# A change to a kernel

A Trainium2 kernel in Tile. Each change is traced through the code before it is run; then its result is given, and at the end why.

## The inputs

From the reference program:

~~~python
D_MODEL = 2048
BATCH = 1
SEQ = 256
DEPTH = 2
CHUNK = 64
Q_BLOCK = 128
CONV_DIM = D_MODEL
CONV_WIDTH = 31
N_HEADS = 16
QK_NOPE = 128
QK_ROPE = 64
QK_HEAD = QK_NOPE + QK_ROPE
V_HEAD = 128
MLA_DIM = N_HEADS * V_HEAD
Q_LORA = 512
KV_LORA = 512
ROPE_THETA = 10000.0
EPS = 1e-6
IN_SIZES = (CONV_DIM, CONV_DIM, CONV_DIM, Q_LORA, KV_LORA, QK_ROPE, MLA_DIM, D_MODEL, D_MODEL)
IN_DIM = 3 * CONV_DIM + Q_LORA + KV_LORA + QK_ROPE + MLA_DIM + 2 * D_MODEL
kernel_name = "hybrid_conformer_mla_gated_merge"
_drawn_inputs = setup_inputs
def setup_inputs(seed: int = 0) -> dict:
    key = jax.random.key(seed)
    ks = jax.random.split(key, 24)
    f32 = jnp.float32
    def nrm(k, shape, scale):
        return jax.random.normal(k, shape, f32) * scale
    def gain(k, shape):
        return 1.0 + 0.02 * jax.random.normal(k, shape, f32)
    x = jax.random.normal(ks[0], (BATCH, SEQ, D_MODEL), f32)
    offsets = jax.random.randint(ks[1], (BATCH, 1), 0, 1024, dtype=jnp.int32)
    positions = offsets + jnp.arange(SEQ, dtype=jnp.int32)[None, :]
    return {
        "x": x,
        "positions": positions,
        "norm_g": gain(ks[2], (DEPTH, D_MODEL)),
        "w_in": nrm(ks[3], (DEPTH, D_MODEL, IN_DIM), D_MODEL ** -0.5),
        "conv_w": nrm(ks[4], (DEPTH, CONV_WIDTH, CONV_DIM), CONV_WIDTH ** -0.5),
        "conv_b": nrm(ks[5], (DEPTH, CONV_DIM), 0.02),
        "conv_ln_g": gain(ks[6], (DEPTH, CONV_DIM)),
        "conv_ln_b": nrm(ks[7], (DEPTH, CONV_DIM), 0.02),
        "q_a_g": gain(ks[8], (DEPTH, Q_LORA)),
        "w_uq": nrm(ks[9], (DEPTH, Q_LORA, N_HEADS * QK_HEAD), Q_LORA ** -0.5),
        "kv_a_g": gain(ks[10], (DEPTH, KV_LORA)),
        "w_ukv": nrm(ks[11], (DEPTH, KV_LORA, N_HEADS * (QK_NOPE + V_HEAD)), KV_LORA ** -0.5),
        "q_norm_g": gain(ks[12], (DEPTH, QK_HEAD)),
        "k_norm_g": gain(ks[13], (DEPTH, QK_HEAD)),
        "w_proj_conv": nrm(ks[14], (DEPTH, CONV_DIM, D_MODEL), CONV_DIM ** -0.5),
        "w_proj_mla": nrm(ks[15], (DEPTH, MLA_DIM, D_MODEL), MLA_DIM ** -0.5),
        "w_out": nrm(ks[16], (DEPTH, D_MODEL, D_MODEL), D_MODEL ** -0.5),
    }
def setup_inputs(seed=0):
    import zlib
    import numpy as np
    out = dict(_drawn_inputs(seed))
    spreads = {}
    factors = {'norm_g': 6.338,
     'conv_b': 4.653,
     'conv_ln_g': 8.0,
     'conv_ln_b': 8.0,
     'q_a_g': 8.0,
     'kv_a_g': 8.0,
     'q_norm_g': 8.0,
     'k_norm_g': 8.0}
    for name, (base, spread) in spreads.items():
        noise = np.random.default_rng([zlib.crc32(name.encode()), seed]).standard_normal(out[name].shape)
        drawn = base * np.exp(spread * noise) if base else spread * noise
        out[name] = __import__('jax').numpy.asarray(drawn.astype(out[name].dtype))
    for name, factor in factors.items():
        out[name] = (out[name] * factor).astype(out[name].dtype)
    return out
~~~

## The kernel

This version passes the check below.

~~~python
from collections import deque
from contextlib import ExitStack
import numpy as np
import concourse.bass as bass
import concourse.tile as tile
from concourse import mybir
from concourse._compat import with_exitstack
from concourse.masks import make_identity
F32 = mybir.dt.float32
F32R = mybir.dt.float32r
I32 = mybir.dt.int32
AF = mybir.ActivationFunctionType
ALU = mybir.AluOpType
AX = mybir.AxisListType
PSUM = bass.MemoryType.PSUM
P = 128
T = 2
SEQ = 256
D = 2048
NCT = D // P
DEPTH = 2
CONV_W = 31
PAD = CONV_W - 1
N_HEADS = 16
NOPE = 128
ROPE = 64
HALF = ROPE // 2
QK = NOPE + ROPE
VH = 128
LORA = 512
DOWN = 2 * LORA + ROPE
NPAIR = N_HEADS // 2
CHUNK = 64
EPS = 1e-6
MASKED = -3.0e38
RSQRT_SEED = float(0x5F3759DF)
O_A, O_GLU, O_CGATE = 0, D, 2 * D
O_DOWN = 3 * D
O_MGATE = O_DOWN + DOWN
O_GCONV = O_MGATE + D
O_GMLA = O_GCONV + D
DOWN_BLOCKS = ((0, 384), (384, 384), (768, 320))
C_CB, C_LG, C_LB, C_QG, C_KG, C_CW = 0, 16, 32, 48, 49, 50
C_N = C_CW + NCT * CONV_W
R_QA, R_KVA, R_QR, R_KR, R_N = 0, LORA, 2 * LORA, 2 * LORA + ROPE, 2 * LORA + 2 * ROPE
KG = 4
KS = 2
N_WARM = 9
SUMS_AFTER = 2
REVOLUTION_PIECES = 6
def revolution_pieces():
    from fractions import Fraction
    pi = Fraction(
        "3.14159265358979323846264338327950288419716939937510582097494459230781640628620899"
    )
    rest, out = 1 / (2 * pi), []
    for i in range(REVOLUTION_PIECES):
        unit = Fraction(1, 1 << (12 * (i + 1)))
        n = int(rest / unit)
        out.append(float(n * unit))
        rest -= n * unit
    return out
def blocks_of_layer():
    s = {"win": [], "wuq": [], "wukv": [], "wpc": [], "wpm": [], "wo": []}
    for _, n in DOWN_BLOCKS:
        s["win"].append(n)
    s["win"] += [512] * 24
    s["wuq"] = [2 * QK] * NPAIR
    s["wukv"] = [2 * (NOPE + VH)] * NPAIR
    for w in ("wpc", "wpm", "wo"):
        s[w] = [512] * 4
    return s
@with_exitstack
def trunk(ctx: ExitStack, tc: tile.TileContext, xT, x, g_in, pos, win, wuq, wukv, wpc, wpm, wo, cst, rows, invf, out):
    nc = tc.nc
    pool = lambda name, bufs, **kw: ctx.enter_context(tc.tile_pool(name=name, bufs=bufs, **kw))
    const = pool("const", 1)
    layer_c = pool("layer_c", 1)
    raw_p = pool("raw", 3)
    split_p = pool("split", 3)
    big = pool("big", 6)
    uv_p = pool("uv", 9)
    work = pool("work", 1)
    work2 = pool("work2", 2)
    wide_p = pool("wide", 4)
    small = pool("small", 2)
    dram = pool("dram", 1, space=bass.MemoryType.DRAM)
    acc_p = pool("acc", 4, space=PSUM)
    tp_p = pool("tp", 2, space=PSUM)
    s_p = pool("s", 1, space=PSUM)
    x1_dram = dram.tile([T, P, D], F32, name="x1_dram")
    streams = {"win": (win, 16), "wuq": (wuq, 4), "wukv": (wukv, 4), "wpc": (wpc, 16), "wpm": (wpm, 16), "wo": (wo, 16)}
    taken = {}
    pieces, splits = [], []
    def plan(layer, stream):
        ap, nk = streams[stream]
        i, at = taken.get((layer, stream), (0, 0))
        n = blocks_of_layer()[stream][i]
        mine = []
        for g in range(nk // KG):
            size = P * KG * n
            pieces.append((ap[layer, at : at + size].rearrange("(p k c) -> p k c", p=P, k=KG), n))
            at += size
            for h in range(KG // KS):
                splits.append((len(pieces) - 1, h, n))
                mine.append(len(splits) - 1)
        taken[layer, stream] = (i + 1, at)
        return nk, n, mine
    plans = []
    for l in range(DEPTH):
        order = [("down", i, "win") for i in range(len(DOWN_BLOCKS))] + [("glu", 0, "win")]
        for b in range(NPAIR):
            order += [("uq", b, "wuq"), ("ukv", b, "wukv")]
            if b + 1 < 8:
                order.append(("glu", b + 1, "win"))
        for kind, s in (("mgate", "win"), ("gmla", "win"), ("pmla", "wpm"), ("gconv", "win"), ("cgate", "win"), ("pconv", "wpc"), ("wout", "wo")):
            order += [(kind, i, s) for i in range(4)]
        plans.append([(k, i, plan(l, s)) for k, i, s in order])
    loaded, done = {}, {}
    LOAD_AHEAD, SPLIT_AHEAD = 2, 2
    SPLIT_SOONER = 100
    def load(i):
        if i >= len(pieces) or i in loaded:
            return
        ap, n = pieces[i]
        t = raw_p.tile([P, KG, n], F32, tag="raw", name=f"raw{i}")
        step = KS if i == 0 else KG
        for k in range(0, KG, step):
            if i == 0:
                load_x(k // step)
            nc.sync.dma_start(t[:, k : k + step, :], ap[:, k : k + step, :])
        loaded[i] = t
    def split(i):
        if i >= len(splits) or i in done:
            return
        piece, h, n = splits[i]
        load(piece)
        r = loaded[piece][:, h * KS : (h + 1) * KS, :]
        hi = split_p.tile([P, KS, n], F32R, tag="hi", name=f"hi{i}")
        lo = split_p.tile([P, KS, n], F32R, tag="lo", name=f"lo{i}")
        with tc.high_priority(offset=SPLIT_SOONER):
            nc.scalar.copy(hi, r)
            nc.vector.tensor_sub(lo, r, hi.bitcast(F32))
        done[i] = hi, lo
        for a in range(1, LOAD_AHEAD + 1):
            load(piece + a)
    attn, fill = deque(), deque()
    budget = {"fill": 0.0, "rate": 0.0}
    def background():
        if attn:
            attn.popleft()()
        budget["fill"] = min(budget["fill"] + budget["rate"], 4.0)
        while fill and budget["fill"] > 0:
            cost, f = fill.popleft()
            budget["fill"] -= cost
            f()
    def drain(q):
        while q:
            f = q.popleft()
            (f[1] if isinstance(f, tuple) else f)()
    def product(planned, stat, evacuate):
        nk, n, mine = planned
        pts = [acc_p.tile([P, 512], F32, tag="acc", name=f"acc{mine[0]}_{t}") for t in range(T)]
        for j, i in enumerate(mine):
            for a in range(SPLIT_AHEAD + 1):
                split(i + a)
            hi, lo = done[i]
            for t in range(T):
                for kk in range(KS):
                    k = j * KS + kk
                    sh, sl = stat(k, t)
                    first, last = k == 0, k == nk - 1
                    nc.tensor.matmul(pts[t][:, :n], sh, hi[:, kk, :], start=first, stop=False)
                    nc.tensor.matmul(pts[t][:, :n], sh, lo[:, kk, :], start=False, stop=False)
                    nc.tensor.matmul(pts[t][:, :n], sl, hi[:, kk, :], start=False, stop=last)
            if j < len(mine) - 1:
                background()
        for t in range(T):
            evacuate(t, pts[t][:, :n])
        background()
    def stat_of(hi, lo):
        return lambda k, t: (hi[:, k, t * P : (t + 1) * P], lo[:, k, t * P : (t + 1) * P])
    def rsqrt(y, ms):
        shape = list(ms.shape)
        t = (wide_p if shape[-1] > 8 else work).tile(shape, F32, tag="w" if shape[-1] > 8 else f"rsq{shape[-1]}", name="rsq_t")
        yi, ti = y.bitcast(I32), t.bitcast(I32)
        nc.vector.tensor_scalar(ti, ms.bitcast(I32), 1, None, op0=ALU.logical_shift_right)
        nc.vector.tensor_scalar(yi, ti, -1.0, RSQRT_SEED, op0=ALU.mult, op1=ALU.add)
        for _ in range(3):
            nc.vector.tensor_mul(t, y, y)
            nc.vector.scalar_tensor_tensor(t, t, -0.5, ms, op0=ALU.mult, op1=ALU.mult)
            nc.vector.scalar_tensor_tensor(y, t, 1.5, y, op0=ALU.add, op1=ALU.mult)
    def rms_factor(out_ap, sums, n):
        ms = small.tile(list(sums.shape), F32, tag=f"ms{sums.shape[-1]}", name="ms")
        nc.vector.tensor_scalar(ms, sums, 1.0 / n, EPS, op0=ALU.mult, op1=ALU.add)
        rsqrt(out_ap, ms)
    ident = const.tile([P, P], F32, name="ident")
    make_identity(nc, ident)
    ones = const.tile([P, P], F32, name="ones")
    nc.vector.memset(ones, 1.0 / D)
    cos2 = const.tile([P, T, 2, HALF], F32, name="cos2")
    sin2 = const.tile([P, T, 2, HALF], F32, name="sin2")
    zeros = work.tile([P, 512], F32R, tag="junk", name="zeros")
    nc.vector.memset(zeros.bitcast(F32), 0.0)
    nc.scalar.copy(sin2[:, 0, 0, :], ones[:, :HALF])
    warm = tp_p.tile([P, 512], F32, tag="tp", name="warm")
    for i in range(N_WARM):
        nc.tensor.matmul(warm, zeros[:, :P], zeros, start=i == 0, stop=i == N_WARM - 1)
    gains = const.tile([P, DEPTH, NCT], F32, name="gains")
    nc.sync.dma_start(gains, g_in)
    x_in = big.tile([P, NCT, SEQ], F32, tag="big", name="x_in")
    x_chunks = [(0, 2), (2, 4), (4, 8), (8, 12), (12, 16)]
    def load_x(i):
        a, b = x_chunks[i]
        nc.sync.dma_start(x_in[:, a:b, :], xT[:, a:b, :])
    def rope_tables():
        n = T * HALF
        invf_t = const.tile([P, HALF], F32, name="invf_t")
        nc.gpsimd.dma_start(invf_t, invf.partition_broadcast(P))
        pos_t = const.tile([P, T], I32, name="pos_t")
        nc.gpsimd.dma_start(pos_t, pos)
        posf = const.tile([P, T], F32, name="posf")
        nc.vector.tensor_copy(posf, pos_t)
        ang = const.tile([P, T, HALF], F32, name="ang")
        for t in range(T):
            nc.vector.tensor_scalar(ang[:, t, :], invf_t, posf[:, t : t + 1], None, op0=ALU.mult)
        ah = const.tile([P, T, HALF], F32R, name="ang_hi")
        nc.vector.tensor_copy(ah, ang)
        al = const.tile([P, T, HALF], F32, name="ang_lo")
        nc.vector.tensor_sub(al, ang, ah.bitcast(F32))
        turn = const.tile([P, T, HALF], F32, name="turn")
        whole = const.tile([P, T, HALF], F32, name="whole")
        frac = const.tile([P, T, HALF], F32, name="frac")
        big_half = 1.5 * 2.0**23
        def reduce_to(dst, src, scale):
            nc.vector.tensor_scalar(whole, src, scale, big_half, op0=ALU.mult, op1=ALU.add)
            nc.vector.tensor_scalar(whole, whole, -big_half, None, op0=ALU.add)
            nc.vector.scalar_tensor_tensor(dst, src, scale, whole, op0=ALU.mult, op1=ALU.subtract)
        first = True
        for piece in revolution_pieces():
            for a in (ah.bitcast(F32), al):
                reduce_to(turn if first else frac, a, piece)
                if not first:
                    nc.vector.tensor_add(turn, turn, frac)
                first = False
        for dst, shift in ((sin2, 0.0), (cos2, 0.25)):
            nc.vector.tensor_scalar(frac, turn, shift, None, op0=ALU.add)
            reduce_to(ang, frac, 1.0)
            for h in range(2):
                nc.scalar.activation(dst[:, :, h, :], ang, AF.Sin, scale=2.0 * np.pi)
    rinv_x = const.tile([P, T], F32, name="rinv_x")
    ss_x = const.tile([P, T, 4], F32, name="ss_x")
    def sum_x():
        tot = small.tile([P, T], F32, tag="totx", name="totx")
        nc.vector.reduce_sum(tot, ss_x, axis=AX.X)
        rms_factor(rinv_x, tot, D)
    h_hi = big.tile([P, NCT, SEQ], F32R, tag="big", name="h_hi")
    h_lo = big.tile([P, NCT, SEQ], F32R, tag="big", name="h_lo")
    load(0)
    for i in range(2, len(x_chunks)):
        load_x(i)
        if i < len(x_chunks) - 1:
            load(i - 1)
    consts = []
    for l in range(DEPTH):
        c = const.tile([P, C_N], F32, name=f"cst{l}")
        consts.append(c)
    for c in range(NCT):
        g = gains[:, 0, c : c + 1]
        nc.scalar.activation(h_hi[:, c, :], x_in[:, c, :], AF.Copy, scale=g)
        nc.vector.scalar_tensor_tensor(
            h_lo[:, c, :], x_in[:, c, :], g, h_hi[:, c, :].bitcast(F32), op0=ALU.mult, op1=ALU.subtract
        )
    def first_sums(t, c):
        xt = wide_p.tile([P, 512], F32, tag="w", name="xres")
        nc.sync.dma_start(xt, x[t, :, c * 512 : (c + 1) * 512])
        junk = work.tile([P, 512], F32, tag="junk", name="junk")
        nc.scalar.activation(junk, xt, AF.Square, accum_out=ss_x[:, t, c : c + 1])
    for l in range(DEPTH):
        last_layer = l == DEPTH - 1
        C = consts[l]
        col = lambda base, i=0, C=C: C[:, base + i : base + i + 1]
        planned = plans[l]
        down_row = big.tile([P, T * DOWN + R_N], F32, tag="big", name=f"down{l}")
        down = down_row[:, : T * DOWN].rearrange("p (t n) -> p t n", t=T)
        row = down_row[:, T * DOWN :]
        nc.sync.dma_start(row, rows[l].partition_broadcast(P))
        nc.sync.dma_start(C, cst[l])
        qkc = big.tile([P, 2, 8, SEQ], F32R, tag="big", name=f"qkc{l}")
        ss_d = small.tile([P, 3, T], F32, tag="ss_d", name="ss_d")
        r_d = small.tile([P, 2, T], F32, tag="r_d", name="r_d")
        kpe = layer_c.tile([P, T, ROPE], F32, tag="kpe", name="kpe")
        ccq = layer_c.tile([P, T, ROPE], F32, tag="ccq", name="ccq")
        ssq_t = layer_c.tile([P, T, ROPE], F32, tag="ssq_t", name="ssq_t")
        gqk = layer_c.tile([P, 1], F32, tag="gqk", name="gqk")
        def down_evac(i, t, ps, down=down):
            at, n = DOWN_BLOCKS[i]
            nc.scalar.activation(down[:, t, at : at + n], ps, AF.Copy, scale=rinv_x[:, t : t + 1])
        def down_after(down=down, qkc=qkc, ss_d=ss_d, r_d=r_d, kpe=kpe, ccq=ccq, ssq_t=ssq_t, gqk=gqk, row=row, C=C):
            for t in range(T):
                for i, (a, n) in enumerate(((0, LORA), (LORA, LORA), (2 * LORA, ROPE))):
                    junk = work.tile([P, 512], F32, tag="junk", name="junk")
                    nc.scalar.activation(junk[:, :n], down[:, t, a : a + n], AF.Square, accum_out=ss_d[:, i, t : t + 1])
            rms_factor(r_d.rearrange("p a t -> p (a t)"), ss_d[:, 0:2, :].rearrange("p a t -> p (a t)"), LORA)
            for i in range(2):
                for t in range(T):
                    d = down[:, t, i * LORA : (i + 1) * LORA]
                    nc.vector.scalar_tensor_tensor(
                        d, d, r_d[:, i, t : t + 1], row[:, i * LORA : (i + 1) * LORA], op0=ALU.mult, op1=ALU.mult
                    )
            for c in range(0, 8, 2):
                tp = tp_p.tile([P, 2, SEQ], F32, tag="tp", name="tp_d")
                for j in range(2):
                    for t in range(T):
                        nc.tensor.transpose(
                            tp[:, j, t * P : (t + 1) * P], down[:, t, (c + j) * P : (c + j + 1) * P], ident
                        )
                nc.scalar.copy(qkc[:, 0, c : c + 2, :], tp)
                nc.vector.tensor_sub(qkc[:, 1, c : c + 2, :], tp, qkc[:, 0, c : c + 2, :].bitcast(F32))
            def gained(dst, table, base):
                g = row[:, base : base + ROPE].unsqueeze(1).broadcast_to([P, T, ROPE])
                nc.vector.tensor_mul(dst, table.rearrange("p t h d -> p t (h d)"), g)
            gained(ccq, cos2, R_KR)
            gained(ssq_t, sin2, R_KR)
            ka = work.tile([P, T, ROPE], F32, tag="qa", name="ka")
            kb = work.tile([P, T, ROPE], F32, tag="qb", name="kb")
            kp = down[:, :, 2 * LORA :]
            nc.vector.tensor_mul(ka, kp, ccq)
            nc.vector.tensor_mul(kb, kp, ssq_t)
            nc.vector.tensor_sub(kpe[:, :, :HALF], ka[:, :, :HALF], kb[:, :, HALF:])
            nc.vector.tensor_add(kpe[:, :, HALF:], kb[:, :, :HALF], ka[:, :, HALF:])
            gained(ccq, cos2, R_QR)
            gained(ssq_t, sin2, R_QR)
            nc.vector.tensor_mul(gqk, C[:, C_QG : C_QG + 1], C[:, C_KG : C_KG + 1])
        qk_t = big.tile([P, 14 * SEQ], F32R, tag="big", name=f"qk_t{l}")
        nope_t = qk_t[:, : 8 * SEQ].rearrange("p (i h s) -> p i h s", i=4, h=2)
        rope_t = qk_t[:, 8 * SEQ : 12 * SEQ].rearrange("p (i h s) -> p i h s", i=2, h=2)
        rope_l = qk_t[:, 12 * SEQ :].rearrange("p (h s) -> p h s", h=2)
        nc.gpsimd.memset(rope_l.bitcast(F32), 0.0)
        pv = big.tile([P, 3584], F32R, tag="big", name=f"pv{l}")
        pt_h, pt_l = (pv[:, i * 768 : (i + 1) * 768].rearrange("p (h q) -> p h q", h=2) for i in range(2))
        v_split = [
            [pv[:, 1536 + i * 512 : 2048 + i * 512].rearrange("p (t h d) -> p t h d", t=T, h=2) for i in (2 * j, 2 * j + 1)]
            for j in range(2)
        ]
        o_sb = big.tile([P, N_HEADS, SEQ], F32, tag="big", name=f"o_sb{l}")
        rinv = layer_c.tile([P, T, N_HEADS], F32, tag="rinv", name="rinv")
        pairs = {}
        def pair_of(b, pairs=pairs, v_split=v_split):
            if b not in pairs:
                pairs[b] = dict(
                    q=work2.tile([P, T, 2, QK], F32, tag="q", name="q"),
                    k=work2.tile([P, T, 2, NOPE], F32, tag="k", name="k"),
                    r=work2.tile([P, 2, T, 2, ROPE], F32, tag="r", name="r"),
                    vh=v_split[b % 2][0],
                    vl=v_split[b % 2][1],
                    ss=small.tile([P, 2, T, 2], F32, tag="ss_p", name="ss_p"),
                )
            return pairs[b]
        def uq_evac(b, t, ps, pair_of=pair_of):
            p = pair_of(b)
            nc.scalar.copy(p["q"][:, t].rearrange("p h d -> p (h d)"), ps)
            for h in range(2):
                junk = work.tile([P, 512], F32, tag="junk", name="junk")
                nc.scalar.activation(
                    junk[:, :QK], ps[:, h * QK : (h + 1) * QK], AF.Square, accum_out=p["ss"][:, 0, t, h : h + 1]
                )
        def ukv_evac(b, t, ps, pair_of=pair_of):
            p = pair_of(b)
            v = ps.rearrange("p (h a d) -> p h a d", h=2, a=2)
            nc.scalar.copy(p["vh"][:, t], v[:, :, 1, :])
            nc.vector.tensor_sub(p["vl"][:, t], v[:, :, 1, :], p["vh"][:, t].bitcast(F32))
            nc.scalar.copy(p["k"][:, t], v[:, :, 0, :])
            for h in range(2):
                junk = work.tile([P, 512], F32, tag="junk", name="junk")
                nc.scalar.activation(junk[:, :NOPE], v[:, h, 0, :], AF.Square, accum_out=p["ss"][:, 1, t, h : h + 1])
        def attention(b, pair_of=pair_of, ss_d=ss_d, kpe=kpe, ccq=ccq, ssq_t=ssq_t, gqk=gqk, nope_t=nope_t, rope_t=rope_t, rope_l=rope_l, o_sb=o_sb, pt_h=pt_h, pt_l=pt_l, rinv=rinv):
            p = pair_of(b)
            st = {}
            def stats():
                ss, q, k = p["ss"], p["q"], p["k"]
                nc.vector.tensor_add(ss[:, 1], ss[:, 1], ss_d[:, 2, :].unsqueeze(2).broadcast_to([P, T, 2]))
                r = small.tile([P, 2, T, 2], F32, tag="r_p", name="r_p")
                flat = lambda a: a.rearrange("p a t h -> p (a t h)")
                rms_factor(flat(r), flat(ss), QK)
                rs = small.tile([P, T, 2], F32, tag="rs_p", name="rs_p")
                nc.vector.tensor_scalar(rs, r[:, 0], float(QK**-0.5), None, op0=ALU.mult)
                st["rs"] = rs
                rk = r[:, 1].unsqueeze(3)
                nc.vector.tensor_mul(k, k, rk.broadcast_to([P, T, 2, NOPE]))
                nc.vector.tensor_mul(
                    p["r"][:, 1], kpe.unsqueeze(2).broadcast_to([P, T, 2, ROPE]), rk.broadcast_to([P, T, 2, ROPE])
                )
                qr = q[:, :, :, NOPE:]
                qa = work.tile([P, T, 2, ROPE], F32, tag="qa", name="qa")
                qb = work.tile([P, T, 2, ROPE], F32, tag="qb", name="qb")
                nc.vector.tensor_mul(qa, qr, ccq.unsqueeze(2).broadcast_to([P, T, 2, ROPE]))
                nc.vector.tensor_mul(qb, qr, ssq_t.unsqueeze(2).broadcast_to([P, T, 2, ROPE]))
                qr = p["r"][:, 0]
                nc.vector.tensor_sub(qr[:, :, :, :HALF], qa[:, :, :, :HALF], qb[:, :, :, HALF:])
                nc.vector.tensor_add(qr[:, :, :, HALF:], qb[:, :, :, :HALF], qa[:, :, :, HALF:])
            halves = (slice(0, ROPE), slice(ROPE, 2 * ROPE))
            def turn_nope(which):
                src = p["qk"[which]]
                tp = tp_p.tile([P, 2, SEQ], F32, tag="tp", name="tp_qk")
                for h in range(2):
                    for t in range(T):
                        nc.tensor.transpose(tp[:, h, t * P : (t + 1) * P], src[:, t, h, :NOPE], ident)
                hi, lo = nope_t[:, 2 * which], nope_t[:, 2 * which + 1]
                if which == 0:
                    nc.scalar.activation(hi, tp, AF.Copy, scale=gqk)
                    nc.vector.scalar_tensor_tensor(lo, tp, gqk, hi.bitcast(F32), op0=ALU.mult, op1=ALU.subtract)
                else:
                    nc.scalar.copy(hi, tp)
                    nc.vector.tensor_sub(lo, tp, hi.bitcast(F32))
            def turn_rope(which):
                src = p["r"][:, which]
                tp = tp_p.tile([P, SEQ], F32, tag="tp", name="tp_rope")
                for t in range(T):
                    nc.tensor.transpose(tp[:, t * P : (t + 1) * P], src[:, t].rearrange("p h d -> p (h d)"), ident)
                for h in range(2):
                    own, other = halves[h], halves[1 - h]
                    nc.scalar.copy(rope_t[own, which, h, :], tp[own])
                    if which == 0:
                        nc.vector.tensor_sub(rope_t[other, 0, h, :], tp[own], rope_t[own, 0, h, :].bitcast(F32))
                    else:
                        nc.scalar.copy(rope_t[other, 1, h, :], tp[own])
                        nc.vector.tensor_sub(rope_l[own, h, :], tp[own], rope_t[own, 1, h, :].bitcast(F32))
            def scores():
                s0 = s_p.tile([P, 2, P], F32, tag="s0", name="s0")
                s1 = s_p.tile([P, 2, SEQ], F32, tag="s1", name="s1")
                for t, s, nkeys in ((0, s0, P), (1, s1, SEQ)):
                    qs, ks = slice(t * P, (t + 1) * P), slice(0, nkeys)
                    for h in range(2):
                        terms = [
                            (rope_t[:, 0, h, qs], rope_t[:, 1, h, ks]),
                            (nope_t[:, 0, h, qs], nope_t[:, 2, h, ks]),
                            (nope_t[:, 0, h, qs], nope_t[:, 3, h, ks]),
                            (nope_t[:, 1, h, qs], nope_t[:, 2, h, ks]),
                            (rope_t[:, 0, h, qs], rope_l[:, h, ks]),
                        ]
                        for n, (qa, ka) in enumerate(terms):
                            nc.tensor.matmul(s[:, h, :], qa, ka, start=n == 0, stop=n == len(terms) - 1)
                    nc.vector.memset(s[:CHUNK, :, nkeys - CHUNK :], MASKED)
                nb = small.tile([P, T, 2], F32, tag="nb", name="nb")
                nc.vector.tensor_reduce(nb[:, 0], s0, axis=AX.X, op=ALU.max, negate=True)
                nc.vector.tensor_reduce(nb[:, 1], s1, axis=AX.X, op=ALU.max, negate=True)
                nc.vector.tensor_mul(nb, nb, st["rs"])
                pr = work.tile([P, 2 * P + 2 * SEQ], F32, tag="pr", name="pr")
                sums = small.tile([P, T, 2], F32, tag="sums", name="sums")
                at = 0
                st["pr"] = []
                for t, s, nkeys in ((0, s0, P), (1, s1, SEQ)):
                    for h in range(2):
                        dst = pr[:, at : at + nkeys]
                        nc.scalar.activation(
                            dst, s[:, h, :], AF.Exp,
                            bias=nb[:, t, h : h + 1], scale=st["rs"][:, t, h : h + 1],
                            accum_out=sums[:, t, h : h + 1],
                        )
                        st["pr"].append(dst)
                        at += nkeys
                nc.vector.reciprocal(rinv[:, :, 2 * b : 2 * b + 2], sums)
            def turn_p():
                pr = st["pr"]
                tp0 = tp_p.tile([P, 2, SEQ], F32, tag="tp", name="tp_p0")
                tp1 = tp_p.tile([P, 2, P], F32, tag="tp", name="tp_p1")
                for h in range(2):
                    nc.tensor.transpose(tp0[:, h, :P], pr[h], ident)
                for h in range(2):
                    nc.tensor.transpose(tp0[:, h, P:], pr[2 + h][:, :P], ident)
                for h in range(2):
                    nc.tensor.transpose(tp1[:, h, :], pr[2 + h][:, P:], ident)
                for dst, src in ((slice(0, SEQ), tp0), (slice(SEQ, SEQ + P), tp1)):
                    nc.scalar.copy(pt_h[:, :, dst], src)
                    nc.vector.tensor_sub(pt_l[:, :, dst], src, pt_h[:, :, dst].bitcast(F32))
            def values():
                o_ps = tp_p.tile([P, 2, SEQ], F32, tag="tp", name="o_ps")
                pt, v = (pt_h, pt_l), (p["vh"], p["vl"])
                for h in range(2):
                    todo = [(0, 0, 0), (1, 0, 0), (1, 1, 0), (1, 0, 1), (0, 1, 0), (0, 0, 1)]
                    for n, (kt, i, j) in enumerate(todo):
                        queries = slice(0, SEQ) if kt == 0 else slice(SEQ, SEQ + P)
                        nc.tensor.matmul(
                            o_ps[:, h, kt * P :], v[j][:, kt, h, :], pt[i][:, h, queries],
                            start=n == 0, stop=n == len(todo) - 1,
                        )
                nc.scalar.copy(o_sb[:, 2 * b : 2 * b + 2, :], o_ps)
                pairs.pop(b)
            attn.append(stats)
            for turn in (turn_rope, turn_nope):
                for which in range(2):
                    attn.append(lambda turn=turn, which=which: turn(which))
            attn.extend((scores, turn_p, values))
        us, vs = {}, {}
        s1 = layer_c.tile([P, SEQ], F32, tag="s1c", name="s1c")
        glu_tp = {}
        def glu_evac(b, t, ps, us=us, glu_tp=glu_tp):
            r = rinv_x[:, t : t + 1]
            su = wide_p.tile([P, 2, 256], F32, tag="w", name="su")
            sg, u = su[:, 0], su[:, 1]
            nc.scalar.activation(sg, ps[:, 256:], AF.Sigmoid, scale=r)
            nc.vector.scalar_tensor_tensor(u, ps[:, :256], r, sg, op0=ALU.mult, op1=ALU.mult)
            if t == 0:
                glu_tp[b] = tp_p.tile([P, 2, SEQ], F32, tag="tp", name="tp_u")
            for j in range(2):
                nc.tensor.transpose(glu_tp[b][:, j, t * P : (t + 1) * P], u[:, j * P : (j + 1) * P], ident)
            if t == T - 1:
                ut = uv_p.tile([P, 2, PAD + SEQ], F32, tag="uv", name="u_t")
                nc.gpsimd.memset(ut[:, :, :PAD], 0.0)
                nc.scalar.copy(ut[:, :, PAD:], glu_tp.pop(b))
                us[b] = ut
        def conv(b, us=us, vs=vs, s1=s1, C=C):
            def tap(k):
                if k == 0:
                    vs[b] = uv_p.tile([P, 2, PAD + SEQ], F32, tag="uv", name="v_t")
                u, v = us[b], vs[b]
                for j in range(2):
                    ct = 2 * b + j
                    w = C[:, C_CW + ct * CONV_W + k : C_CW + ct * CONV_W + k + 1]
                    dst, src = v[:, j, :SEQ], u[:, j, k : k + SEQ]
                    if k == 0:
                        i = nc.vector.tensor_scalar(
                            dst, src, w, C[:, C_CB + ct : C_CB + ct + 1], op0=ALU.mult, op1=ALU.add
                        )
                    else:
                        i = nc.vector.scalar_tensor_tensor(dst, src, w, dst, op0=ALU.mult, op1=ALU.add)
                    tc.keep_in_program_order(i)
                if k == CONV_W - 1:
                    for j in range(2):
                        if b == 0 and j == 0:
                            nc.vector.tensor_copy(s1, v[:, j, :SEQ])
                        else:
                            nc.vector.tensor_add(s1, s1, v[:, j, :SEQ])
                    us.pop(b)
            for k in range(CONV_W):
                fill.append((0.7, lambda k=k: tap(k)))
        def layernorm(vs=vs, s1=s1, C=C):
            s2 = work2.tile([P, 2, SEQ], F32, tag="k", name="s2")
            stats = work2.tile([P, 3, SEQ], F32, tag="q", name="ln_stats")
            mu_sb, ms, rstd = (stats[:, i] for i in range(3))
            wide = lambda a: a.unsqueeze(1).broadcast_to([P, 2, SEQ])
            def mean():
                mu = tp_p.tile([P, SEQ], F32, tag="tp", name="mu")
                nc.tensor.matmul(mu, ones, s1, start=True, stop=True)
                nc.vector.tensor_copy(mu_sb, mu)
            def centre(b):
                v = vs[b][:, :, :SEQ]
                nc.vector.tensor_sub(v, v, wide(mu_sb))
                if b == 0:
                    nc.scalar.activation(s2, v, AF.Square)
                else:
                    sq = wide_p.tile([P, 2, SEQ], F32, tag="w", name="sq")
                    nc.scalar.activation(sq, v, AF.Square)
                    nc.vector.tensor_add(s2, s2, sq)
            def var():
                ps = tp_p.tile([P, SEQ], F32, tag="tp", name="var")
                for j in range(2):
                    nc.tensor.matmul(ps, ones, s2[:, j, :], start=j == 0, stop=j == 1)
                nc.vector.tensor_scalar(ms, ps, EPS, None, op0=ALU.add)
                rsqrt(rstd, ms)
            def apply(b):
                v = vs[b][:, :, :SEQ]
                nc.vector.tensor_mul(v, v, wide(rstd))
                for j in range(2):
                    ct = 2 * b + j
                    nc.scalar.activation(
                        v[:, j, :], v[:, j, :], AF.Silu,
                        bias=C[:, C_LB + ct : C_LB + ct + 1], scale=C[:, C_LG + ct : C_LG + ct + 1],
                    )
            fill.append((0.8, mean))
            for b in range(8):
                fill.append((1.2, lambda b=b: centre(b)))
            fill.append((4.5, var))
            for b in range(8):
                fill.append((0.7, lambda b=b: apply(b)))
        keep = {}
        def four(evac_src, dst_hi, dst_lo, c, t):
            tp = tp_p.tile([P, 4, P], F32, tag="tp", name="tp4")
            for j in range(4):
                nc.tensor.transpose(tp[:, j, :], evac_src[:, j * P : (j + 1) * P], ident)
            sl = (slice(None), slice(4 * c, 4 * c + 4), slice(t * P, (t + 1) * P))
            nc.scalar.copy(dst_hi[sl], tp)
            nc.vector.tensor_sub(dst_lo[sl], tp, dst_hi[sl].bitcast(F32))
        def mgate_evac(c, t, ps, keep=keep, o_sb=o_sb, rinv=rinv):
            if c == 0 and t == 0:
                keep["o"] = [big.tile([P, NCT, SEQ], F32R, tag="big", name=f"oT{i}") for i in range(2)]
            g = wide_p.tile([P, 4, P], F32, tag="w", name="gate")
            heads = slice(4 * c, 4 * c + 4)
            nc.scalar.activation(g, ps.rearrange("p (h d) -> p h d", h=4), AF.Silu, scale=rinv_x[:, t : t + 1])
            nc.vector.tensor_mul(g, g, rinv[:, t, heads].unsqueeze(2).broadcast_to([P, 4, P]))
            tp = tp_p.tile([P, 4, P], F32, tag="tp", name="tp_mg")
            for j in range(4):
                nc.tensor.transpose(tp[:, j, :], g[:, j, :], ident)
            z = o_sb[:, heads, t * P : (t + 1) * P]
            nc.vector.tensor_mul(z, tp, z)
            if t == T - 1:
                hi, lo = (a[:, heads, :] for a in keep["o"])
                nc.scalar.copy(hi, o_sb[:, heads, :])
                nc.vector.tensor_sub(lo, o_sb[:, heads, :], hi.bitcast(F32))
        def gmla_evac(c, t, ps, keep=keep):
            if c == 0 and t == 0:
                keep["ym"] = big.tile([P, T, D], F32, tag="big", name="ym")
            nc.scalar.activation(keep["ym"][:, t, c * 512 : (c + 1) * 512], ps, AF.Sigmoid, scale=rinv_x[:, t : t + 1])
        def pmla_evac(c, t, ps, keep=keep):
            y = keep["ym"][:, t, c * 512 : (c + 1) * 512]
            nc.vector.tensor_mul(y, ps, y)
        def gconv_evac(c, t, ps, keep=keep):
            if c == 0 and t == 0:
                keep["sc"] = big.tile([P, T, D], F32, tag="big", name="sc")
            nc.scalar.activation(keep["sc"][:, t, c * 512 : (c + 1) * 512], ps, AF.Sigmoid, scale=rinv_x[:, t : t + 1])
        def cgate_evac(c, t, ps, keep=keep, vs=vs):
            if c == 0 and t == 0:
                keep["yc"] = [big.tile([P, NCT, SEQ], F32R, tag="big", name=f"ycT{i}") for i in range(2)]
            g = wide_p.tile([P, 512], F32, tag="w", name="gate")
            nc.scalar.activation(g, ps, AF.Silu, scale=rinv_x[:, t : t + 1])
            tp = tp_p.tile([P, 4, P], F32, tag="tp", name="tp_cg")
            for j in range(4):
                nc.tensor.transpose(tp[:, j, :], g[:, j * P : (j + 1) * P], ident)
            for i in range(2):
                v = vs[2 * c + i][:, :, t * P : (t + 1) * P]
                nc.vector.tensor_mul(v, tp[:, 2 * i : 2 * i + 2, :], v)
            if t == T - 1:
                hi, lo = keep["yc"]
                for b in (2 * c, 2 * c + 1):
                    v = vs[b][:, :, :SEQ]
                    nc.scalar.copy(hi[:, 2 * b : 2 * b + 2, :], v)
                    nc.vector.tensor_sub(lo[:, 2 * b : 2 * b + 2, :], v, hi[:, 2 * b : 2 * b + 2, :].bitcast(F32))
        def pconv_evac(c, t, ps, keep=keep):
            if c == 0 and t == 0:
                keep["y"] = [big.tile([P, NCT, SEQ], F32R, tag="big", name=f"yT{i}") for i in range(2)]
            blk = slice(c * 512, (c + 1) * 512)
            g = wide_p.tile([P, 512], F32, tag="w", name="gate")
            nc.vector.tensor_mul(g, ps, keep["sc"][:, t, blk])
            nc.vector.tensor_add(g, g, keep["ym"][:, t, blk])
            four(g, *keep["y"], c, t)
        def wout_evac(c, t, ps, keep=keep, l=l, last_layer=last_layer):
            blk = slice(c * 512, (c + 1) * 512)
            xt = wide_p.tile([P, 512], F32, tag="w", name="xres")
            nc.gpsimd.dma_start(xt, (x if l == 0 else x1_dram)[t, :, blk])
            nc.vector.tensor_add(xt, ps, xt)
            if last_layer:
                nc.sync.dma_start(out[t, :, blk], xt)
                return
            nc.gpsimd.dma_start(x1_dram[t, :, blk], xt)
            if c == 0 and t == 0:
                keep["h"] = [big.tile([P, NCT, SEQ], F32R, tag="big", name=f"hT{i}") for i in range(2)]
            junk = work.tile([P, 512], F32, tag="junk", name="junk")
            nc.scalar.activation(junk, xt, AF.Square, accum_out=ss_x[:, t, c : c + 1])
            tp = tp_p.tile([P, 4, P], F32, tag="tp", name="tp_h")
            for j in range(4):
                nc.tensor.transpose(tp[:, j, :], xt[:, j * P : (j + 1) * P], ident)
            hi, lo = keep["h"]
            for j in range(4):
                ct = 4 * c + j
                g = gains[:, l + 1, ct : ct + 1]
                a = hi[:, ct, t * P : (t + 1) * P]
                nc.scalar.activation(a, tp[:, j, :], AF.Copy, scale=g)
                nc.vector.scalar_tensor_tensor(
                    lo[:, ct, t * P : (t + 1) * P], tp[:, j, :], g, a.bitcast(F32), op0=ALU.mult, op1=ALU.subtract
                )
        for kind, i, pl in planned:
            if kind == "down":
                if l == 0 and i == 0:
                    attn.extend([lambda: None] * SUMS_AFTER)
                    for t in range(T):
                        for c in range(0, 4, 2):
                            attn.append(lambda t=t, c=c: (first_sums(t, c), first_sums(t, c + 1)))
                    attn.append(sum_x)
                elif i == 0:
                    sum_x()
                product(pl, stat_of(h_hi, h_lo), lambda t, ps, i=i: down_evac(i, t, ps))
                if l == 0 and i == 0:
                    rope_tables()
                if i == len(DOWN_BLOCKS) - 1:
                    down_after()
            elif kind == "glu":
                budget["rate"] = 0.6
                product(pl, stat_of(h_hi, h_lo), lambda t, ps, i=i: glu_evac(i, t, ps))
                conv(i)
            elif kind == "uq":
                product(pl, lambda k, t: (qkc[:, 0, k, t * P : (t + 1) * P], qkc[:, 1, k, t * P : (t + 1) * P]),
                        lambda t, ps, i=i: uq_evac(i, t, ps))
            elif kind == "ukv":
                product(pl, lambda k, t: (qkc[:, 0, 4 + k, t * P : (t + 1) * P], qkc[:, 1, 4 + k, t * P : (t + 1) * P]),
                        lambda t, ps, i=i: ukv_evac(i, t, ps))
                attention(i)
                if i == NPAIR - 1:
                    layernorm()
            elif kind == "mgate":
                budget["rate"] = 1.2
                if i == 3:
                    drain(attn)
                product(pl, stat_of(h_hi, h_lo), lambda t, ps, i=i: mgate_evac(i, t, ps))
            elif kind == "gmla":
                product(pl, stat_of(h_hi, h_lo), lambda t, ps, i=i: gmla_evac(i, t, ps))
            elif kind == "pmla":
                product(pl, stat_of(*keep["o"]), lambda t, ps, i=i: pmla_evac(i, t, ps))
            elif kind == "gconv":
                product(pl, stat_of(h_hi, h_lo), lambda t, ps, i=i: gconv_evac(i, t, ps))
            elif kind == "cgate":
                if i == 0:
                    drain(fill)
                product(pl, stat_of(h_hi, h_lo), lambda t, ps, i=i: cgate_evac(i, t, ps))
            elif kind == "pconv":
                product(pl, stat_of(*keep["yc"]), lambda t, ps, i=i: pconv_evac(i, t, ps))
            else:
                product(pl, stat_of(*keep["y"]), lambda t, ps, i=i: wout_evac(i, t, ps))
        if not last_layer:
            h_hi, h_lo = keep["h"]
def _blocked(w, widths):
    k, at, out = w.shape[0] // (KG * P), 0, []
    for n in widths:
        b = w[:, at : at + n].reshape(k, KG, P, n).transpose(0, 2, 1, 3)
        out.append(b.reshape(-1))
        at += n
    return np.concatenate(out)
def _columns():
    cols = [np.arange(O_DOWN, O_DOWN + DOWN)]
    for b in range(8):
        cols += [np.arange(O_A + 256 * b, O_A + 256 * (b + 1)), np.arange(O_GLU + 256 * b, O_GLU + 256 * (b + 1))]
    for o in (O_MGATE, O_GMLA, O_GCONV, O_CGATE):
        cols.append(np.arange(o, o + D))
    return np.concatenate(cols)
def _layout(inp):
    f = lambda n: np.asarray(inp[n])
    bl = blocks_of_layer()
    cols = _columns()
    x = f("x").reshape(SEQ, D)
    pc = lambda v: v.reshape(NCT, P).T
    cst = np.zeros((DEPTH, P, C_N), np.float32)
    rows = np.zeros((DEPTH, R_N), np.float32)
    for l in range(DEPTH):
        for at, n in ((C_CB, "conv_b"), (C_LG, "conv_ln_g"), (C_LB, "conv_ln_b")):
            cst[l, :, at : at + NCT] = pc(f(n)[l])
        for at, n in ((C_QG, "q_norm_g"), (C_KG, "k_norm_g")):
            cst[l, :, at] = f(n)[l, :NOPE]
        cst[l, :, C_CW:] = f("conv_w")[l].reshape(CONV_W, NCT, P).transpose(2, 1, 0).reshape(P, -1)
        rows[l] = np.concatenate([f("q_a_g")[l], f("kv_a_g")[l], f("q_norm_g")[l, NOPE:], f("k_norm_g")[l, NOPE:]])
    invf = (10000.0 ** (-(np.arange(0, ROPE, 2).astype(np.float64) / ROPE))).astype(np.float32)
    both = lambda n, s: np.stack([_blocked(f(n)[l], bl[s]) for l in range(DEPTH)])
    return {
        "xT": np.ascontiguousarray(x.reshape(SEQ, NCT, P).transpose(2, 1, 0)),
        "x": x.reshape(T, P, D),
        "g": np.ascontiguousarray(f("norm_g").reshape(DEPTH, NCT, P).transpose(2, 0, 1)),
        "pos": np.ascontiguousarray(f("positions").reshape(T, P).T),
        "win": np.stack([_blocked(f("w_in")[l][:, cols], bl["win"]) for l in range(DEPTH)]),
        "wuq": both("w_uq", "wuq"),
        "wukv": both("w_ukv", "wukv"),
        "wpc": both("w_proj_conv", "wpc"),
        "wpm": both("w_proj_mla", "wpm"),
        "wo": both("w_out", "wo"),
        "cst": cst,
        "rows": rows,
        "invf": invf,
    }
def kernel(**inputs):
    import concourse.bacc as _bacc
    from concourse.bass_utils import run_bass_kernel_spmd as _run
    nc = _bacc.Bacc("TRN2", target_bir_lowering=False, num_devices=1)
    arrays, args = {}, []
    for name, a in _layout(inputs).items():
        a = np.ascontiguousarray(a)
        arrays[f"in_{name}"] = a
        args.append(nc.dram_tensor(f"in_{name}", a.shape, mybir.dt.from_np(a.dtype), kind="ExternalInput").ap())
    args.append(nc.dram_tensor("out_0", (T, P, D), F32, kind="ExternalOutput").ap())
    with tile.TileContext(nc, schedule_with_timeline_sim=True) as tc:
        trunk(tc, *args)
    r = _run(nc, [arrays], core_ids=[0])
    return r.results[0]["out_0"].reshape(1, SEQ, D)
~~~

## The check

Each version is built for the chip and then run in the instruction-level simulator with its race detector on. The run must end, and the outputs must be finite and agree with the reference within bounds. A version can fail by a data race, a semaphore race, a deadlock, NaN or inf, wrong values, a read of memory that it has not written, or a refusal by the build. The simulator fills memory that was never written with NaN and refuses most reads of bytes that still belong to an earlier tile. Tile gives a tile its slot at its first write; tiles of one tag take their slots in the order in which the code first writes them, while other ready work may be reordered; a deadlock over slots is found when the kernel is built.

## Change 1, to the kernel above

~~~diff
--- before.py
+++ after.py
@@ -46,7 +46,7 @@
 KG = 4
 KS = 2
 N_WARM = 9
-SUMS_AFTER = 2
+SUMS_AFTER = 1
 REVOLUTION_PIECES = 6
 def revolution_pieces():
     from fractions import Fraction
@@ -273,7 +273,7 @@
         )
     def first_sums(t, c):
         xt = wide_p.tile([P, 512], F32, tag="w", name="xres")
-        nc.sync.dma_start(xt, x[t, :, c * 512 : (c + 1) * 512])
+        tc.keep_in_program_order(nc.sync.dma_start(xt, x[t, :, c * 512 : (c + 1) * 512]))
         junk = work.tile([P, 512], F32, tag="junk", name="junk")
         nc.scalar.activation(junk, xt, AF.Square, accum_out=ss_x[:, t, c : c + 1])
     for l in range(DEPTH):
@@ -284,8 +284,9 @@
         down_row = big.tile([P, T * DOWN + R_N], F32, tag="big", name=f"down{l}")
         down = down_row[:, : T * DOWN].rearrange("p (t n) -> p t n", t=T)
         row = down_row[:, T * DOWN :]
-        nc.sync.dma_start(row, rows[l].partition_broadcast(P))
-        nc.sync.dma_start(C, cst[l])
+        def load_consts(row=row, C=C, l=l):
+            tc.keep_in_program_order(nc.sync.dma_start(row, rows[l].partition_broadcast(P)))
+            tc.keep_in_program_order(nc.sync.dma_start(C, cst[l]))
         qkc = big.tile([P, 2, 8, SEQ], F32R, tag="big", name=f"qkc{l}")
         ss_d = small.tile([P, 3, T], F32, tag="ss_d", name="ss_d")
         r_d = small.tile([P, 2, T], F32, tag="r_d", name="r_d")
@@ -669,13 +670,15 @@
                     attn.append(sum_x)
                 elif i == 0:
                     sum_x()
+                elif i == 1:
+                    load_consts()
                 product(pl, stat_of(h_hi, h_lo), lambda t, ps, i=i: down_evac(i, t, ps))
                 if l == 0 and i == 0:
                     rope_tables()
                 if i == len(DOWN_BLOCKS) - 1:
                     down_after()
             elif kind == "glu":
-                budget["rate"] = 0.6
+                budget["rate"] = 0.5
                 product(pl, stat_of(h_hi, h_lo), lambda t, ps, i=i: glu_evac(i, t, ps))
                 conv(i)
             elif kind == "uq":
@@ -688,7 +691,7 @@
                 if i == NPAIR - 1:
                     layernorm()
             elif kind == "mgate":
-                budget["rate"] = 1.2
+                budget["rate"] = 1.0
                 if i == 3:
                     drain(attn)
                 product(pl, stat_of(h_hi, h_lo), lambda t, ps, i=i: mgate_evac(i, t, ps))
~~~

### Trace

1. The diff, hunk by hunk.
 - `SUMS_AFTER` 2 → 1: one fewer no-op ahead of `first_sums` and `sum_x` in `attn`; touches `ss_x`, `rinv_x`, tags "w" and "junk".
 - `first_sums`: the load of `xt` gets `keep_in_program_order`.
 - The loads of `row` and `C` move into `load_consts`, also kept in program order; touches `down_row` (tag "big") and `consts[l]`.
 - `load_consts()` is called before the product of down block 1.
 - Fill rate 0.6 → 0.5 from "glu" on, and 1.2 → 1.0 from "mgate" on; touches the tracing time of taps and layernorm steps, tag "uv" (9 slots), and the tags "q", "k", "w", "tp".

2. Is `rinv_x` written before `down_evac` reads it? For "win", nk = 16, so `mine` has 4 × 2 = 8 splits. `background()` runs after j = 0..6, seven times before evacuation, and once after it. The queue is now 1 no-op, 4 `first_sums` pairs and `sum_x`, six entries, so `sum_x` runs at the sixth call (j = 5). The old queue of seven ended at j = 6. All eight `ss_x[:, t, c]` columns are written at calls 2 to 5, ahead of `reduce_sum(tot, ss_x)`. `rinv_x` exists before `scale=rinv_x[:, t : t + 1]`.

3. Who reads `row` and `C` first? `row` is read in `down_after`, after block 2. `C` is read there for `gqk`, and later by taps. In layer 1, leftover fill from layer 0 is emptied by `drain(fill)` at cgate 0, and it binds layer 0's `C`. `load_consts()` at i == 1 comes before all these reads in both layers. The branch is reached, because `if l == 0 and i == 0` and `elif i == 0` both fail at i = 1. The bare call uses the definition of the current layer.

4. Does the order of first writes in "big" change? `down_row` is now first written by `down_evac(0, 0)` instead of the row DMA. Between the two points, no other "big" tile is written: `qkc` comes in `down_after`. `qk_t` is the exception, since `nc.gpsimd.memset(rope_l...)` is traced before the loop. The order becomes `qk_t`, `down_row`, `qkc`, where it was `down_row`, `qk_t`, `qkc`.
 - Layer 0: `x_in`, `h_hi`, `h_lo`, `qk_t`, `down_row` and `qkc` make six. `pv` takes the slot of `x_in` and `o_sb` the slot of `down_row`.
 - Layer 1: at the boundary the live tiles are the `yT` pair, released after the last wout matmul, and the `hT` pair. `qk_t` and `down_row` fit the remaining two slots in either order.
 - `row` and `down` are disjoint columns, [2176, 3328) against [0, 2176).

5. Can the pinned DMAs block the sync queue? Each `xt` load needs a "w" slot out of 4. A slot frees after its Square on ScalarE, which needs only that `xt` and the single "junk" slot. The junk slot is first held by `zeros`, which the nine warm matmuls release. Weight loads queued behind the `xt` loads wait on that chain and on their own "raw" slots. `load_consts` needs `down_row`'s slot, already taken by block 0's evacuation, whose weights were traced earlier. `C` has its own tile. No cycle forms.

6. Fill budget in the glu phase. Each "glu" product gives 8 `background()` calls. "uq" and "ukv" have nk = 4, two splits, and give 2 calls each. During glu 0 the queue is empty, and 8 × 0.5 reaches the cap of 4.0. `conv(0)` then queues 31 taps at 0.7, which cost 21.7 per block.
 - From uq 0 to ukv 7 there are 8 × 4 + 7 × 8 = 88 calls, worth 44.
 - The first call stays capped at 4, so spending is about 47.5, or 68 taps.
 - Conv 0 and conv 1 finish, and conv 2 begins at about call 80, at the end of glu 7's matmuls.

7. Does "uv" overflow its 9 slots? `u_b` is written at the end of glu b. `v_b` is written at tap 0, and `u_b` is freed after tap 30. With spending at 4 + 0.5(n − 1), conv 0 ends near call 36 and conv 1 near call 79.
 - u6 is written after call 4 + 5 × 12 + 7 = 71. Live before it are v0, v1 and u1..u5, seven tiles, so u6 makes eight.
 - v2 comes at about call 80. u1 is free by then, leaving v0, v1, u2..u6 and v2, eight tiles.
 - u7 is written after call 83 and makes nine.
 - v3 is written after conv 2's last tap has released u2, so the count stays at nine. Each later v replaces a u in the same way.
 - Even if u7 preceded v2, the steady count at a conv in progress is eight blocks plus one. In layer 0, a slot taker that waits for a freed slot waits for it on VectorE taps traced earlier.
 - Layer 1 starts with fill near the cap. Its u0 is written after layer 0's v tiles are consumed in cgate, and the counts repeat.

8. Does anything read the conv results before the fill traces them? The total is 8 × 21.7 + 0.8 + 9.6 + 4.5 + 5.6 = 194.1, with about 146.6 left after ukv 7. The mgate, gmla, pmla and gconv products give 16 × 8 = 128 calls at 1.0, so about 18.6 remains. That covers `apply`, `var` and most of `centre`. At the old rates, about 138 against 153.6 finished early. Now `if i == 0: drain(fill)` traces the rest before the product of cgate 0. The reads `vs[2 * c + i]` in `cgate_evac` therefore follow every `apply`. The deque keeps taps, `mean`, `centre`, `var` and `apply` in order.

9. Slots in the drained burst. `mean` now falls near call 127, when the attention is long drained, so `stats` ("q") and `s2` ("k") find free slots. `mu` and `var` take "tp" one after the other. Each is read at once by a VectorE op, and gconv holds no "tp" tile. `sq` and `rsq_t` in "w" die within their own step. The last gconv evacuation precedes the drain, so the "acc" tiles free independently of it.

10. Is the attention timing touched? `attn` pops one entry per call regardless of rate. `values` for pair 7 is the eighth entry and still runs at the last call of mgate 0. Heads 14 and 15 are read only in mgate 3, so those reads are unchanged by the diff.

11. Weighing. No operand, shape or engine changes, and Tile derives the semaphores from traced order, which steps 2, 3 and 8 keep. The riskiest new access is `cgate_evac` reading `vs` while layernorm is unfinished, and `drain(fill)` closes it. Next come the exactly full "uv" tag and the pinned sync loads. Both could at worst give a slot deadlock at build, and steps 5 and 7 trace no cycle. The version is expected to pass.

Verdict before the run: it passes the check (chance of passing: 85 in 100).

### Result

The version passed the check.

## Why change 1 passed

A near version read memory that it had not written, or went out of bounds:

~~~text
RuntimeError: Attempt to read data for sbuf tensor rinv_x_122 (id: 13) accessed memory that's uninitialized
~~~

From that version to this one:

~~~diff
--- before.py
+++ after.py
@@ -47,5 +47,5 @@
 KS = 2
 N_WARM = 9
-SUMS_AFTER = 3
+SUMS_AFTER = 1
 REVOLUTION_PIECES = 6
 def revolution_pieces():
@@ -679,5 +679,5 @@
                     down_after()
             elif kind == "glu":
-                budget["rate"] = 0.6
+                budget["rate"] = 0.5
                 product(pl, stat_of(h_hi, h_lo), lambda t, ps, i=i: glu_evac(i, t, ps))
                 conv(i)
@@ -692,5 +692,5 @@
                     layernorm()
             elif kind == "mgate":
-                budget["rate"] = 1.2
+                budget["rate"] = 1.0
                 if i == 3:
                     drain(attn)
~~~

The tightest place is the first write of `rinv_x` in layer 0. `sum_x` is traced from the `attn` queue, one entry per `background()` call, and `down_evac` reads `scale=rinv_x[:, t : t + 1]` right after the matmuls of down block 0. For "win", nk = 16 gives 4 pieces of 2 splits, 8 in all. `if j < len(mine) - 1: background()` therefore gives 7 calls before `evacuate`. The queue holds `SUMS_AFTER` no-ops, 4 `first_sums` pairs and `sum_x`.

The rule comes from the code: `SUMS_AFTER` + 5 must not exceed 7. With 1, `sum_x` runs at call 6. The original 2 put it at call 7, the last one in time.

The near version had `SUMS_AFTER = 3`, which makes 8 entries. `sum_x` then falls to the `background()` after both evacuations. Tile takes dependencies from traced order, so nothing made `down_evac` wait for a write of `rinv_x`. The message names `rinv_x_122` as uninitialized but not the reader; in that version's code the only reads of `rinv_x` traced before `sum_x` are the two `down_evac` calls of block 0. The same read stands in the passing kernels, protected by the earlier place of `sum_x`. On a chip, block 0 of `down` would likely be scaled by stale bytes (not run).

The trace in hindsight. Step 2 decided it: 7 calls before evacuation, `sum_x` at call 6.

Step 4 says "`qk_t` and `down_row` fit the remaining two slots in either order". Layer 1's memset of `qk_t` comes when the `yT` and `hT` pairs fill four slots and `ym` and `sc` are released, so that holds. The totals of steps 6 to 8 recount correctly: 88 calls, 47.5 spent, 194.1 total, 18.6 left for `drain(fill)`. One clause of step 6 is false: conv 2 begins at call 80, but glu 7 gives calls 77 to 84, so call 80 falls midway through its matmuls and not "at the end of glu 7's matmuls". The slot count of step 7 does not depend on it.

Step 5 rested on the unprinted meaning of `keep_in_program_order`. The result settles that the build finds no slot deadlock from the full "uv" tag or the pinned loads.

To carry over. When a change moves work inside a deferred queue that pops one entry per call, count the calls traced before the first reader and check that the writer's place in the queue is within that count.
